# A change to a kernel

A Trainium2 kernel in raw Bass. Each change is traced through the code before it is run; then its result is given, and at the end why.

## The inputs

From the reference program:

~~~python
D_MODEL = 1024
BATCH = 1
SEQ = 128
DEPTH = 1
DEC_BATCH = 1
DEC_SEQ = 512
PAST_LEN = 128
GRID_W = 64
HR = 4
DK_R = 128
DV_R = 128
RET_CHUNK = 64
HG = 4
DK_G = 64
DV_G = 128
GATE_RANK = 16
GLA_TAU = 16.0
GLA_CHUNK = 16
MIX_W = HR * DV_R + HG * DV_G
IN_SIZES = (HR * DK_R, HR * DK_R, HR * DV_R, HR * DV_R,
            HG * DK_G, HG * DK_G, HG * DV_G, HG * DV_G,
            GATE_RANK, GATE_RANK)
IN_COLS = sum(IN_SIZES)
N_GROUPS = 4
EXPERTS_PER_GROUP = 8
N_EXPERTS = N_GROUPS * EXPERTS_PER_GROUP
TOP_K_INNER = 2
D_EXPERT = 256
ROPE_BASE = 10000.0
EPS = 1e-6
kernel_name = 'hybrid_retention_gla_hmoe_diffusion_step'
~~~

The reference program's inputs, by name, type and shape:

~~~text
x_prompt: float32 [1, 128, 1024]
x_sample: float32 [1, 512, 1024]
state_ret_fwd: float32 [1, 1, 4, 128, 128]
state_ret_bwd: float32 [1, 1, 4, 128, 128]
state_gla_fwd: float32 [1, 1, 4, 64, 128]
state_gla_bwd: float32 [1, 1, 4, 64, 128]
c: float32 [1, 1024]
c_ctx: float32 [1024]
w_ada: float32 [1, 1024, 6144]
b_ada: float32 [1, 6144]
norm1_w: float32 [1, 1024]
w_in: float32 [1, 1024, 3616]
ret_decay_fwd: float32 [1, 4]
ret_decay_bwd: float32 [1, 4]
ret_norm_w: float32 [1, 512]
gla_gate_w_fwd: float32 [1, 16, 256]
gla_gate_b_fwd: float32 [1, 256]
gla_gate_w_bwd: float32 [1, 16, 256]
gla_gate_b_bwd: float32 [1, 256]
gla_norm_w: float32 [1, 512]
w_out: float32 [1, 1024, 1024]
norm2_w: float32 [1, 1024]
router_group_w: float32 [1, 1024, 4]
router_group_b: float32 [1, 4]
router_expert_w: float32 [1, 1024, 32]
router_expert_b: float32 [1, 32]
expert_w_gate: float32 [1, 32, 1024, 256]
expert_w_up: float32 [1, 32, 1024, 256]
expert_w_down: float32 [1, 32, 256, 1024]
final_norm_w: float32 [1024]
~~~

## The kernel

This version passes the check below. Parts that the changes do not touch are left out, as marked.

~~~python
from contextlib import ExitStack
import concourse.bass as bass
from concourse import mybir
P = 128
D = 1024
KC = D // P
N_LAT = 512
N_CTX = 128
T = N_LAT + N_CTX
TILES = T // P
CTX = TILES - 1
LT = N_LAT // P
HEADS = 4
GLA_DK = 64
GRID_W = 64
RANK = 16
NE = 32
NG = 4
EPG = NE // NG
DE = 256
FC = DE // P
SLOTS = 64
MAX_OVER = 19
BLOCKS = NE + MAX_OVER
EARLY = 3
NOWHERE = 65536
EPS = 1e-6
ITEM = 256
UNIT = KC * ITEM
RING = 4
STRIP = N_LAT + N_LAT - P
LEVELS = [64, 32, 16, 8, 4, 2, 1]
LEV_TILES = [(0, 2), (2, 4), (4, 5)]
IN_COLS = 3616
WEIGHTS = 7
TOKS = 3
END_SLOT, PICK_SLOTS, OVER_SLOT = (NE - 7) % WEIGHTS, [(NE - 6) % WEIGHTS, (NE - 5) % WEIGHTS], (NE - 4) % WEIGHTS
IN_ITEMS = [("gq", 2048, 256), ("gk", 2304, 256), ("glr", 3584, 32),
# ... lines 39 to 41 left out
CARRY_AFTER = 12
LEVEL_AFTER = 4
C_IDENT, C_ROT, C_COS, C_SIN, C_MASK = 0, 128, 256, 768, 1280
C_ONES = C_MASK + 7 * P
C_TRI = C_ONES + P
C_IOTA = C_TRI + P
C_TOK = C_IOTA + 64 + 9
C_GAT = C_TOK + TILES
C_SCA = C_GAT + 2 * TILES
C_OUT = C_SCA + 2 * TILES
C_POS = C_OUT + 1
C_ONE = C_POS + 2
C_SEL = C_ONE + 1
C_END = C_SEL + 4
C_LOW = C_END
C_ALL = C_LOW + 32
R_RELF, R_RELB, R_TF, R_TB = 0, STRIP, 2 * STRIP, 2 * STRIP + N_LAT
R_END = 2 * STRIP + 2 * N_LAT
# ... lines 60 to 62 left out
ALU = mybir.AluOpType
ACT = mybir.ActivationFunctionType
AX = mybir.AxisListType.X
class Steps:
    def __init__(self, sem, order):
        self.sem, self.order, self.n = sem, list(order), 0
    def done(self, ins, key):
        assert self.order[self.n] == key, (self.order[self.n], key)
        self.n += 1
        ins.then_inc(self.sem, 1)
    def wait(self, eng, key):
        eng.wait_ge(self.sem, self.order.index(key) + 1)
def rots_after(i, c):
    seq = [(i, c) for i in range(3, 7) for c in range(2)] + [(7, 0)]
    return seq[seq.index((i, c)) - 1] if (i, c) in seq[1:] else None
def rest_after(i):
    return [0, 1] if i == 0 else [i + 1]
def combined_after(i):
    return {3: [], 4: rest_after(3) + rest_after(4)}.get(i, rest_after(i))
def sums_after(i):
    return {0: [], 2: [], 3: [2], 4: [3], 5: [4, 5]}.get(i, rest_after(i - 1))
SUMS_READ = {5: 0, 8: 1, 12: 2}
def turn(t):
    return [("xT", t, half) for half in range(2)]
def chunk(m, i):
    return [("ada", m, i)]
START = chunk(0, 0) + chunk(0, 1) + chunk(0, 2) + chunk(0, 3) + [("bT",)] + turn(0) + chunk(1, 0) + turn(1) + [("mT", 0)]
START += turn(2) + chunk(1, 1) + turn(3) + turn(4) + chunk(1, 2) + chunk(1, 3) + [("mT", 1)]
def plan_loads():
    loads = [("ada", m, i) for m in range(2) for i in range(4)]
    for i in range(len(IN_ITEMS)):
        loads += [("in", i)] + [("rest", r) for r in rest_after(i)]
    return loads + [("out", n) for n in range(D // ITEM)]
# ... lines 96 to 130 left out
def plan_outputs():
    order = [("o", "g", "ctx"), ("rs", "ctx"), ("rkT",), ("o", "g", 0), ("rs", 0, 0), ("rs", 0, 1), ("T", "g", "ctx"),
             ("o", "g", 1), ("rs", 0, 2), ("rs", 0, 3), ("T", "g", 0),
             ("o", "g", 2), ("rst", 0), ("rst", 1), ("T", "g", 1),
             ("o", "g", 3), ("T", "g", 2), ("o", "r", "ctx")] + [("rs", 1, s) for s in range(LT)]
    order += [("T", "g", 3), ("o", "r", 0)]
    for h in range(1, HEADS):
        order += [("rs", h + 1, s) for s in range(LT) if h + 1 < HEADS] + [("T", "r", "ctx" if h == 1 else h - 2), ("o", "r", h)]
    order += [("T", "r", 2), ("T", "r", 3)]
    return [(job, job[1:] if job[0] in "oT" else None) for job in order]
BLOCKS_OUT = [block for job, block in plan_outputs() if job[0] == "o"]
def build(nc, inp, outs):
# ... lines 143 to 146 left out
    JOBS, LOADS = plan_banks(), plan_loads()
# ... lines 148 to 150 left out
    with ExitStack() as ctx:
        def sb(name, shape, dt=F32):
            return ctx.enter_context(nc.sbuf_tensor(name, shape, dt))
        def sem(name):
            return ctx.enter_context(nc.semaphore(name))
        mod_raw = nc.dram_tensor("mod_sums", (2, 4 * D), F32).ap()
        mod_dram = nc.dram_tensor("mod_rows", (2, 6 * D), F32).ap()
        hn_dram = nc.dram_tensor("hn_rows", (T, D), F32).ap()
        ys_dram = nc.dram_tensor("pick_rows", (2 * T * 2, 512), F32).ap()
        x2_dram = nc.dram_tensor("x2_rows", (T, D), F32).ap()
        A = sb("qkv_gates_tables", [P, 9 * UNIT + D])
        Q, tail = A[:, 0:3 * KC * T], A[:, 3 * KC * T:3 * KC * T + 2 * UNIT]
        B = sb("weights_x_h", [P, 9 * UNIT])
        W, xf, H = B[:, 0:4 * UNIT], B[:, 4 * UNIT:4 * UNIT + TILES * D], B[:, 4 * UNIT + TILES * D:9 * UNIT]
        X = xf.rearrange("p (t c) -> p t c", t=TILES)
        G = sb("attention", [P, 5 * 4 * T])
# ... lines 167 to 178 left out
        S = sb("small", [P, 1000])
        at = [0]
        def small(*shape):
            n = 1
            for v in shape:
                n *= v
            ap = S[:, at[0]:at[0] + n]
            at[0] += n
            if len(shape) == 2:
                ap = ap.rearrange("p (a b) -> p a b", a=shape[0])
            if len(shape) == 3:
                ap = ap.rearrange("p (a b c) -> p a b c", a=shape[0], b=shape[1])
            return ap
# ... lines 192 to 246 left out
        exb = [A[:, n * 3 * UNIT:(n + 1) * 3 * UNIT] for n in range(3)] + [B[:, n * 3 * UNIT:(n + 1) * 3 * UNIT] for n in range(3)]
        exb += [G[:, 5 * D:11 * D]]
        exd = [v[:, 2 * UNIT:3 * UNIT].rearrange("p (j n) -> p j n", j=FC) for v in exb]
        exgu = [v[:, 0:2 * UNIT].rearrange("p (a k f) -> p a k f", a=2, k=KC) for v in exb]
        xg = [G[0:SLOTS, n * D:(n + 1) * D] for n in range(TOKS)]
        xte = [G[:, 3 * D + n * 512:3 * D + (n + 1) * 512].rearrange("p (k s) -> p k s", k=KC) for n in range(2)]
        yb = [G[:, 4 * D + n * 512:4 * D + (n + 1) * 512] for n in range(2)]
        e0 = 5 * 4 * T - 6 * P
        sil = [G[:, e0 + n * P:e0 + (n + 1) * P] for n in range(2)]
# ... lines 256 to 278 left out
        def scratch(area):
            used = [0]
            def take(*shape):
                n = 1
                for v in shape:
                    n *= v
                ap = area[:, used[0]:used[0] + n]
                used[0] += n
                assert used[0] <= area.shape[1]
                return ap if len(shape) == 1 else ap.rearrange("p (a b) -> p a b", a=shape[0]) if len(shape) == 2 else \
                    ap.rearrange("p (a b c) -> p a b c", a=shape[0], b=shape[1])
            return take
# ... lines 291 to 302 left out
        bank = [ctx.enter_context(nc.psum_tensor(f"bank{n}", [P, 512], F32)) for n in range(8)]
# ... lines 304 to 306 left out
        def where(job):
            n = job_at[job]
            return n % NB1, n // NB1
        def bk(job):
            return bank[where(job)[0]]
        def is_filled(eng, job):
            b, turn = where(job)
            eng.wait_ge(filled[b], turn + 1)
        def is_drained(eng, job):
            b, turn = where(job)
            eng.wait_ge(drained[b], turn + 1)
        def drains(ins, job):
            ins.then_inc(drained[where(job)[0]], 1)
# ... lines 320 to 333 left out
        NL = len(LEVELS)
# ... lines 335 to 365 left out
        for job, block in plan_outputs():
# ... lines 367 to 369 left out
            if job[0] == "o":
# ... lines 371 to 375 left out
                pool_order += [("rs", block)]
            elif job == ("rs", "ctx"):
                dve_order += ["cmask"]
            elif job == ("rkT",):
                dve_order += ["kdec"]
            elif job[0] == "rs" and job[2] == LT - 1:
                dve_order += [("rm", job[1])]
            if job == ("T", "r", 2):
# ... lines 384 to 411 left out
        def load_used(eng, n):
            load = LOADS[n]
            if load[0] == "ada":
# ... lines 415 to 417 left out
                else:
                    eng.wait_ge(filled[where(("mr",))[0]] if m == 0 else scale_summed, 1)
            elif load[0] == "rest":
                dve.wait(eng, ("acc", load[1]))
            elif load[0] == "in":
                name, _, w = IN_ITEMS[load[1]]
                is_filled(eng, ("v", load[1], CTX) if name in ("gv", "rv") else ("p", load[1], max(1, w // P) - 1, "ctx"))
            else:
                is_filled(eng, ("mix", CTX, load[1]))
        def load_ready(eng, n):
            eng.wait_ge(landed[n % RING], 16 * (n // RING + 1))
        gu_landed = [sem(f"gate_up_weights{n}_landed") for n in range(WEIGHTS)]
        dn_landed = [sem(f"down_weights{n}_landed") for n in range(WEIGHTS)]
        xg_landed = [sem(f"tokens{n}_landed") for n in range(TOKS)]
        xg_turned, xte_ready, gu_filled = sem("tokens_turned"), sem("tokens_ready"), sem("gate_up_filled")
        sil_ready, hid_ready, y_filled = sem("silu_ready"), sem("hidden_ready"), sem("expert_done")
        hid_turned, hidT_ready, y_ready = sem("hidden_turned"), sem("hidden_turned_ready"), sem("expert_rows_ready")
        ys_written = [sem(f"expert_rows_written{n}") for n in range(2)]
        x2_written, x2_written_late, x2_written_ctx = sem("x2_written"), sem("late_x2_written"), sem("context_x2_written")
        s_g2 = sem("g2_landed")
        ov_gu_landed, ov_dn_landed = sem("overflow_gate_up_landed"), sem("overflow_down_landed")
        idxc_set, sidxc_set = sem("slot_tokens_set"), sem("slot_rows_set")
        over_filled, over_slots = sem("overflow_slots_filled"), sem("overflow_slots_ready")
        turns_begun, gathers_begun, scatters_begun = sem("turns_begun"), sem("gathers_begun"), sem("scatters_begun")
        xe_landed, tokens_zero = sem("x2_rows_landed"), sem("tokens_zero")
        yp_landed = [sem(f"pick_rows{n}_landed") for n in range(TILES)]
        x3_ready, none_set = sem("x3_ready"), sem("zero_column_set")
        ss3_ready, ms3_ready, rs3_ready = sem("final_squares_ready"), sem("final_means_ready"), sem("final_roots_ready")
        yo_ready, yo_written, over_read = sem("final_ready"), sem("final_written"), sem("overflow_read")
        factors_ready, factors_begun = sem("row_factors_ready"), sem("row_factors_begun")
        block = ctx.enter_context(nc.Block())
        @block.sync
        def _(sp):
            for n in range(len(LOADS)):
                src, dst = w_src(n)
                if n >= RING:
                    load_used(sp, n - RING)
                sp.dma_start(dst, src).then_inc(landed[n % RING], 16)
            def load_gate(e, b, s):
                sp.dma_start(exb[b][:, 0:UNIT], ewg_v[bass.ds(e * P, P), :]).then_inc(s, 16)
            def load_up(e, b, s):
                sp.dma_start(exb[b][:, UNIT:2 * UNIT], ewu_v[bass.ds(e * P, P), :]).then_inc(s, 16)
            def load_gate_up(e, b, s):
                load_gate(e, b, s)
                load_up(e, b, s)
            def load_down(e, b, s):
                sp.dma_start(exd[b], ewd_v[bass.ds(e, 1)].rearrange("e (j p) n -> p (e j) n", p=P)).then_inc(s, 16)
            ewg_v = ewg.rearrange("a e (p k) f -> (a e p) (k f)", p=P)
            ewu_v = ewu.rearrange("a e (p k) f -> (a e p) (k f)", p=P)
            ewd_v = ewd.rearrange("a e f n -> (a e) f n")
            def mod_rows(m, dst):
                for cond in range(2):
                    sp.dma_start(dst[cond], mod_dram[cond:cond + 1, m * D:(m + 1) * D].partition_broadcast(P)).then_inc(s_bc, 16)
# ... lines 471 to 491 left out
            for e in range(3):
                load_gate_up(e, e, gu_landed[e])
                load_down(e, e, dn_landed[e])
            for cond, dst in enumerate((g2l, g2d)):
                for half in range(2):
                    sp.dma_start(dst[half * SLOTS:(half + 1) * SLOTS, :],
                                 mod_dram[cond:cond + 1, 5 * D + half * 512:5 * D + (half + 1) * 512].partition_broadcast(SLOTS)
                                 ).then_inc(s_g2, 16)
            out = [LOADS.index(("out", n)) for n in range(4)]
# ... lines 501 to 503 left out
            is_filled(sp, ("hT", 1, 1))
            load_up(4, 4, gu_landed[4])
            dve.wait(sp, ("hn", LT - 1))
            load_gate(6, 6, gu_landed[6])
            load_used(sp, out[0])
            load_gate(4, 4, gu_landed[4])
            sp.wait_ge(x2_written_late, 16 * 2)
            is_filled(sp, ("hT", LT - 1, 1))
            load_down(4, 4, dn_landed[4])
            load_used(sp, out[1])
            load_gate(3, 3, gu_landed[3])
            load_used(sp, out[2])
            load_up(3, 3, gu_landed[3])
            load_used(sp, out[3])
            load_down(3, 3, dn_landed[3])
            load_up(5, 5, gu_landed[5])
            load_down(5, 5, dn_landed[5])
            dve.wait(sp, ("hn", CTX))
            load_up(6, 6, gu_landed[6])
            load_down(6, 6, dn_landed[6])
            sp.wait_ge(x2_written_ctx, 16)
            is_filled(sp, ("hT", CTX, 1))
            load_gate(5, 5, gu_landed[5])
            for e in range(WEIGHTS, NE):
                b = e % WEIGHTS
                sp.wait_ge(gu_filled, e - WEIGHTS + 1)
                load_gate_up(e, b, gu_landed[b])
                sp.wait_ge(y_filled, e - WEIGHTS + 1)
                load_down(e, b, dn_landed[b])
            sp.wait_ge(y_filled, NE - WEIGHTS + 1)
            for t in range(TILES):
                sp.dma_start(xe[t], x2_dram[t * P:(t + 1) * P, :]).then_inc(xe_landed, 16)
            sp.dma_start(fnb, final_w.rearrange("(a n) -> a n", a=1).partition_broadcast(P)).then_inc(s_fin, 16)
            dve.wait(sp, "dest")
            n_over = sp.value_load(over[0:1, 0:1], min_val=0, max_val=MAX_OVER)
            with sp.If(n_over > 0):
                with sp.Fori(0, n_over) as i:
                    e = sp.value_load(over[0:1, bass.ds(i + 1, 1)], min_val=0, max_val=NE - 1)
                    sp.wait_ge(y_filled, NE + i)
                    load_gate_up(e, OVER_SLOT, ov_gu_landed)
                    load_down(e, OVER_SLOT, ov_dn_landed)
            sp.wait_ge(ys_written[0], n_over * 16 + 16 * (NE // 2))
# ... lines 546 to 559 left out
        def _(pool):
            chain = [0]
            def link(ins):
                chain[0] += 1
                ins.then_inc(pool_chain, 1)
                pool.wait_ge(pool_chain, chain[0])
# ... lines 566 to 570 left out
            def root(ap, key, rkey):
                dve.wait(pool, key)
                pool_done(nc.gpsimd.tensor_tensor(ap, ap, power[:, 0:ap.shape[1]], ALU.pow), rkey)
# ... lines 574 to 641 left out
            def scaled_queries(h):
                act.wait(pool, ("qtab", h))
                if h >= 1:
                    is_filled(pool, ("o", "r", h - 1))
                link(nc.gpsimd.tensor_tensor(qd[0], rqk[:, 0, h, 0:N_LAT], qtab[0], ALU.mult))
                pool_done(nc.gpsimd.tensor_tensor(qd[1], rqk[:, 0, h, 0:N_LAT], qtab[1], ALU.mult), ("qd", h))
# ... lines 648 to 654 left out
            def gather_rows(b, index):
                pool.indirect_dma_start(xg[b], None, hn_dram[:, :], bass.IndirectOffsetOnAxis(ap=index.bitcast(U32), axis=0),
                                        bounds_check=T - 1, oob_is_err=False).then_inc(xg_landed[b], 16)
            def scatter_rows(e, n, index):
                pool.wait_ge(y_ready, e + 1)
                pool.sem_inc(scatters_begun, 1)
                pool.indirect_dma_start(ys_dram[:, :], bass.IndirectOffsetOnAxis(ap=index.bitcast(U32), axis=0), yb[n], None,
                                        bounds_check=2 * T * 2 - 1, oob_is_err=False).then_inc(ys_written[n], 16)
            nc.gpsimd.memset(none[:, :], 0.0).then_inc(none_set, 1)
            for n in range(2):
# ... lines 665 to 682 left out
            with pool.If(n_over > 0):
                with pool.Fori(0, n_over) as i:
                    pool.wait_ge(xg_turned, NE + i)
                    pool.sem_inc(gathers_begun, 1)
                    nc.gpsimd.tensor_copy(idxc[0][:, :], idx[:, bass.ds(NE + i, 1)]).then_inc(idxc_set, 1)
                    pool.wait_ge(idxc_set, 1 + i)
                    pool.sem_inc(gathers_begun, 1)
                    gather_rows(NE % TOKS, idxc[0][:, :])
                    pool.wait_ge(y_ready, NE + i + 1)
                    pool.sem_inc(scatters_begun, 1)
                    nc.gpsimd.tensor_copy(sidxc[0][:, :], sidx[:, bass.ds(NE + i, 1)]).then_inc(sidxc_set, 1)
                    pool.wait_ge(sidxc_set, 1 + i)
                    scatter_rows(NE + i, 0, sidxc[0][:, :])
# ... lines 696 to 699 left out
        def _(sc):
            chain = [0]
            def link(ins):
                chain[0] += 1
                ins.then_inc(act_chain, 1)
                sc.wait_ge(act_chain, chain[0])
# ... lines 706 to 718 left out
            def turned_half(t):
                job = ("xT", t, 0)
                is_filled(sc, job)
                drains(f(hT[:, 0:4, t * P:(t + 1) * P], bk(job)[:, :].rearrange("p (k t) -> p k t", k=4), ACT.Copy), job)
# ... lines 723 to 742 left out
            def query_tables(h):
                if h == 0:
                    dve.wait(sc, "qkB")
                else:
                    pool_s.wait(sc, ("qd", h - 1))
                link(f(qtab[0], tft[0], ACT.Exp, scale=lg[:, 0, h:h + 1]))
                act.done(f(qtab[1], tft[1], ACT.Exp, scale=lg[:, 1, h:h + 1]), ("qtab", h))
            def read_sums(q):
                sc.wait_ge(mod_summed, 4 * q + 4)
                if q:
                    sc.wait_ge(s_sums, 32 * q)
                act.done(f(mrow, mod_ps[:, :], ACT.Copy), ("mrow", q))
                act.wait(sc, ("mrow", q))
                for a in range(2):
                    sc.dma_start(mod_raw[a:a + 1, q * D:(q + 1) * D].rearrange("a (r c n) -> (a c) r n", c=2, n=P),
                                 mrow[64 * a:64 * a + 64:32, :].rearrange("c (r n) -> c r n", n=P)).then_inc(s_sums, 16)
# ... lines 759 to 868 left out
            def hn_out(t):
                dve.wait(sc, ("hn", t))
                sc.dma_start(hn_dram[t * P:(t + 1) * P, :].rearrange("t d -> t d"), hn[t % 2]).then_inc(s_hnw[t % 2], 16)
                sc.dma_start(x2_dram[t * P:(t + 1) * P, :], X[:, t, :]).then_inc(x2_written if t < 2 else x2_written_late if t < LT else x2_written_ctx, 16)
            def turned_rows(t):
                for half in range(2):
                    job = ("hT", t, half)
                    is_filled(sc, job)
                    if t >= 1:
                        is_filled(sc, ("lg", t - 1))
                    drains(f(hnT[:, 4 * half:4 * half + 4, :], bk(job)[:, :].rearrange("p (k t) -> p k t", k=4), ACT.Copy), job)
# ... lines 880 to 889 left out
            dve.wait(sc, ("x2", CTX, 3))
            act.done(f(spare[:, 3 * ITEM:], X[:, CTX, 3 * ITEM:], ACT.Square, accum_out=ss[:, CTX:CTX + 1]), ("ss2", CTX))
            turned_rows(CTX)
            hn_out(CTX)
            is_filled(sc, ("lg", CTX))
            sc.wait_ge(none_set, 1)
            for e in range(TOKS):
                f(xg[e], none[0:SLOTS, 0:1].to_broadcast([SLOTS, D]), ACT.Copy).then_inc(tokens_zero, 1)
            dve.wait(sc, "diffs")
            act.done(f(rdiff, rdiff, ACT.Exp), "rexp")
            def turned_tokens(e, n, free):
                sc.wait_ge(xg_turned, e + 1)
                if free is not None:
                    sc.wait_ge(gu_filled, free)
                f(xte[n], bank[n][:, :].rearrange("p (k s) -> p k s", k=KC), ACT.Copy).then_inc(xte_ready, 1)
            def silu(e, n, free):
                sc.wait_ge(gu_filled, e + 1)
                if free is not None:
                    sc.wait_ge(hid_ready, free)
                f(sil[n], bank[2 + n][:, 0:P], ACT.Silu).then_inc(sil_ready, 1)
            for h in range(2):
                sc.wait_ge(s_hnw[h], 16 * (3 - h))
            turned_tokens(0, 0, None)
            dve.wait(sc, "dest")
            silu(0, 0, None)
            turned_tokens(1, 1, None)
            for e in range(NE - 1):
                silu(e + 1, (e + 1) % 2, e if e else None)
                if e + 2 < NE:
                    turned_tokens(e + 2, e % 2, e + 1)
            n_over = sc.value_load(over[0:1, 0:1], min_val=0, max_val=MAX_OVER)
            with sc.If(n_over > 0):
                with sc.Fori(0, n_over) as i:
                    turned_tokens(NE + i, 0, NE + i)
                    silu(NE + i, 0, NE + i)
            for t in range(TILES):
                sc.wait_ge(x3_ready, t + 1)
                f(yp[t][:, D:2 * D], xe[t], ACT.Square, accum_out=ss[:, t:t + 1]).then_inc(ss3_ready, 1)
        @block.vector
        def _(dv):
            chain = [0]
            def link(ins):
                chain[0] += 1
                ins.then_inc(dve_chain, 1)
                dv.wait_ge(dve_chain, chain[0])
            v = nc.vector
            def mean_square(out, total, n):
                return v.tensor_scalar(out, total, 1.0 / n, EPS, ALU.mult, ALU.add)
            dv.wait_ge(s_ident, 32)
            def turned_half(t):
                job = ("xT", t, 1)
                is_filled(dv, job)
                drains(v.tensor_copy(hT[:, 4:KC, t * P:(t + 1) * P], bk(job)[:, :].rearrange("p (k t) -> p k t", k=4)), job)
            def modulation(m):
                job = ("mT", m)
                is_filled(dv, job)
                ins = v.tensor_tensor(mcol[:, 2 * m:2 * m + 2], bk(job)[:, 0:2 * KC].rearrange("p (k a) -> p a k", a=2),
                                      bcol[:, m:m + 1].to_broadcast([P, 2, KC]), ALU.add)
                drains(ins, job)
# ... lines 949 to 973 left out
            for t in range(TILES):
                is_drained(dv, ("xT", t, 0))
                is_drained(dv, ("xT", t, 1))
            for a, (part, lo, hi) in enumerate((("lat", 0, N_LAT), ("ctx", N_LAT, T))):
                for k in range(0, KC, 2):
                    dve.done(v.tensor_scalar(hT[:, k, lo:hi], hT[:, k, lo:hi], mcol[:, 2 + a, k:k + 1], mcol[:, a, k:k + 1],
                                             ALU.mult, ALU.add), ("hT", k, part))
            def level_scores(n):
                for m, (t0, t1) in enumerate(LEV_TILES):
# ... lines 983 to 1089 left out
            def pieces(b):
                return bk(("o", *b))[:, :].rearrange("p (a e) -> p a e", a=4)
            def centre(b):
                job, n = ("o", *b), BLOCKS_OUT.index(b)
                is_filled(dv, job)
                if n >= 2:
                    is_filled(dv, ("T", *BLOCKS_OUT[n - 2]))
                link(v.tensor_reduce(st1, pieces(b), AX, ALU.add))
                link(v.tensor_scalar(st1, st1, 1.0 / P, None, ALU.mult))
                dve.done(v.tensor_tensor(onorm[n % 2][:, :, :], pieces(b), st1.unsqueeze(2).to_broadcast([P, 4, P]), ALU.subtract),
                         ("cen", b))
                drains(v.memset(marks[:, n:n + 1], 0.0), job)
            def squares(b):
                act.wait(dv, ("sq", b))
                if BLOCKS_OUT.index(b):
                    dve.wait(dv, ("on", BLOCKS_OUT[BLOCKS_OUT.index(b) - 1]))
                link(v.tensor_reduce(st2, sq, AX, ALU.add))
                dve.done(mean_square(st2, st2, P), ("ms", b))
            def scaled(b):
                pool_s.wait(dv, ("rs", b))
                n = BLOCKS_OUT.index(b)
                o, roots = onorm[n % 2][:, :, :], st2.unsqueeze(2).to_broadcast([P, 4, P])
                if b[0] == "g":
                    if n >= 2:
                        is_filled(dv, ("T", *BLOCKS_OUT[n - 2]))
                    dve.done(v.tensor_tensor(o, pieces(b), roots, ALU.mult), ("on", b))
                    drains(v.memset(marks[:, n:n + 1], 0.0), ("o", *b))
                else:
                    dve.done(v.tensor_tensor(o, o, roots, ALU.mult), ("on", b))
# ... lines 1119 to 1192 left out
            def logits(t):
                job = ("lg", t)
                is_filled(dv, job)
                drains(v.scalar_tensor_tensor(lgt[:, t, :], bk(job)[:, 0:36], rstd[:, t:t + 1], logit_bias[:, int(t == CTX)],
                                              ALU.mult, ALU.add), job)
            def rows(x, t0, t1):
                return x[:, t0:t1]
            def group_max(x, m, eq, i, t0, t1, n):
                low = kiota[:, C_LOW - C_IOTA:C_LOW - C_IOTA + n].unsqueeze(1).to_broadcast([P, t1 - t0, n])
                up = kiota[:, 0:n].unsqueeze(1).to_broadcast([P, t1 - t0, n])
                m, eq, i = rows(m, t0, t1), rows(eq, t0, t1), rows(i, t0, t1)
                link(v.tensor_reduce(m, x, AX, ALU.max))
                link(v.tensor_tensor(eq, x, m.unsqueeze(2).to_broadcast([P, t1 - t0, n]), ALU.is_equal))
                link(v.scalar_tensor_tensor(eq, eq, -100.0, up, ALU.mult, ALU.add))
                link(v.tensor_reduce(i, eq, AX, ALU.min))
                link(v.tensor_tensor(eq, low, i.unsqueeze(2).to_broadcast([P, t1 - t0, n]), ALU.is_equal))
# ... lines 1209 to 1213 left out
            gat = kiota[:, C_GAT - C_IOTA:C_GAT - C_IOTA + 2 * TILES].rearrange("p (k t) -> p k t", k=2)
            def choose(t0, t1, part):
                nt = t1 - t0
                shape = [P, nt, NG, EPG]
                def by_group(x):
                    return rows(x, t0, t1).unsqueeze(3).to_broadcast(shape)
                def by_expert(x):
                    return rows(x, t0, t1).unsqueeze(2).to_broadcast(shape)
# ... lines 1222 to 1243 left out
            pick_p = rsmall(2, TILES)
            def place_picks(t0, t1, part):
                job, nt = ("pos", part), t1 - t0
                is_filled(dv, job)
                place = bk(job)[:, 0:nt * NE].rearrange("p (t e) -> p t e", e=NE).unsqueeze(1).to_broadcast([P, 2, nt, NE])
                link(v.tensor_tensor(products[:, :, t0:t1], hot[:, :, t0:t1], place, ALU.mult))
                link(v.tensor_reduce(pick_p[:, :, t0:t1], products[:, :, t0:t1], AX, ALU.add))
                ins = v.tensor_tensor(oh_slot[:, :, t0:t1], kiota[:, 0:SLOTS].unsqueeze(1).unsqueeze(1).to_broadcast([P, 2, nt, SLOTS]),
                                      pick_p[:, :, t0:t1].unsqueeze(3).to_broadcast([P, 2, nt, SLOTS]), ALU.is_equal)
                if part:
                    dve.done(ins, "onehots")
                else:
                    drains(ins, job)
# ... lines 1257 to 1309 left out
            def spread(x, n):
                return x.unsqueeze(3).to_broadcast([P, 2, TILES, n])
# ... lines 1312 to 1318 left out
            is_filled(dv, job)
            dve.done(v.tensor_scalar(idx[:, 0:NE], bk(job)[0:SLOTS, 0:NE], float(NOWHERE), None, ALU.add), "idx")
            drains(v.tensor_scalar(den, p2, 1.0, None, ALU.add), job)
            is_drained(dv, job)
# ... lines 1323 to 1347 left out
            link(v.tensor_reduce(q, pick_steps, AX, ALU.add))
            link(v.scalar_tensor_tensor(pick_p, q, -float(SLOTS), pick_p, ALU.mult, ALU.add))
            link(v.tensor_tensor(oh_slot, kiota[:, 0:SLOTS].unsqueeze(1).unsqueeze(1).to_broadcast([P, 2, TILES, SLOTS]),
                                 spread(pick_p, SLOTS), ALU.is_equal))
            link(v.tensor_tensor(products, hot, ov_at.unsqueeze(1).unsqueeze(1).to_broadcast([P, 2, TILES, NE]), ALU.mult))
            link(v.tensor_reduce(over_at, products, AX, ALU.add))
# ... lines 1354 to 1373 left out
            def overflow_slots():
                dv.wait_ge(over_filled, 1)
                blocks = slice(NE, BLOCKS)
                v.tensor_scalar(idx[:, blocks], bank[5][0:SLOTS, 0:MAX_OVER], float(NOWHERE), None, ALU.add)
                v.tensor_scalar(ctxslot[:, blocks], bank[5][:, 32:32 + MAX_OVER], float(4 * N_LAT - NOWHERE), None, ALU.is_ge)
                v.tensor_scalar(sidx[:, blocks], bank[5][:, 32:32 + MAX_OVER], out, None, ALU.add)
                v.tensor_copy(wslot[:, blocks], bank[5][:, 32 + MAX_OVER:32 + 2 * MAX_OVER]).then_inc(over_slots, 1)
            def hidden(e, n, free):
                dv.wait_ge(sil_ready, e + 1)
                if free is not None:
                    dv.wait_ge(hid_turned, free)
                v.tensor_tensor(hid[n], sil[n], bank[2 + n][:, P:2 * P], ALU.mult).then_inc(hid_ready, 1)
            def hidden_columns(e, n, free):
                dv.wait_ge(hid_turned, e + 1)
                if free is not None:
                    dv.wait_ge(y_filled, free)
                v.tensor_copy(hidT[n], bank[6 + n][:, 0:P].rearrange("p (j s) -> p j s", j=FC)).then_inc(hidT_ready, 1)
            def link_over(ins, count):
                ins.then_inc(over_read, 1)
                dv.wait_ge(over_read, count)
                dv.sem_inc(factors_begun, 1)
            def row_factors(e, n, is_ctx):
                v.scalar_tensor_tensor(g2s[n], g2d, is_ctx, g2l, ALU.mult, ALU.add).then_inc(factors_ready, 1)
            def expert_rows(e, n, written, weight):
                dv.wait_ge(factors_ready, e + 1)
                dv.wait_ge(y_filled, e + 1)
                if written is not None:
                    dv.wait_ge(ys_written[n], written)
                v.scalar_tensor_tensor(yb[n], bank[4 + n][:, :], weight, g2s[n], ALU.mult, ALU.mult).then_inc(y_ready, 1)
            for h in range(2):
                dv.wait_ge(s_hnw[h], 16 * (3 - h))
            hidden(0, 0, None)
            hidden_columns(0, 0, None)
            row_factors(0, 0, ctxslot[:, 0:1])
            for e in range(NE):
                if e + 1 < NE:
                    hidden(e + 1, (e + 1) % 2, e if e else None)
                expert_rows(e, e % 2, 16 * (e // 2) if e >= 2 else None, wslot[:, e:e + 1])
                if e == 0:
                    overflow_slots()
                if e + 1 < NE:
                    hidden_columns(e + 1, (e + 1) % 2, e if e else None)
                    row_factors(e + 1, (e + 1) % 2, ctxslot[:, e + 1:e + 2])
            n_over = dv.value_load(over[0:1, 0:1], min_val=0, max_val=MAX_OVER)
            with dv.If(n_over > 0):
                with dv.Fori(0, n_over) as i:
                    hidden(NE + i, 0, NE + i)
                    hidden_columns(NE + i, 0, NE + i)
                    link_over(v.tensor_copy(st1[:, 0:1], ctxslot[:, bass.ds(NE + i, 1)]), 2 * i + 1)
                    link_over(v.tensor_copy(st1[:, 1:2], wslot[:, bass.ds(NE + i, 1)]), 2 * i + 2)
                    row_factors(NE + i, 0, st1[:, 0:1])
                    expert_rows(NE + i, 0, 16 * (NE // 2) + 16 * i, st1[:, 1:2])
            dv.wait_ge(s_fin, 16)
            def mean_squares(t):
                dv.wait_ge(ss3_ready, t + 1)
                mean_square(rstd[:, t:t + 1], ss[:, t:t + 1], D).then_inc(ms3_ready, 1)
            def final_rows(t):
                dv.wait_ge(rs3_ready, t + 1)
                v.scalar_tensor_tensor(xe[t], xe[t], rstd[:, t:t + 1], fnb, ALU.mult, ALU.mult).then_inc(yo_ready, 1)
# ... lines 1433 to 1446 left out
        def _(te):
            order = [0]
            def starts(job):
                assert JOBS[order[0]] == job, (JOBS[order[0]], job)
                order[0] += 1
                b, turn = where(job)
                if turn:
                    te.wait_ge(drained[b], turn)
                return bank[b]
            def fills(ins, job):
                ins.then_inc(filled[where(job)[0]], 1)
            mm, tr = nc.tensor.matmul, nc.tensor.transpose
            def keep_warm(n):
                for _ in range(n):
                    mm(mod_ps[:, :].rearrange("p (a c) -> p a c", a=4), ident[:, :], ident[:, :].unsqueeze(1).to_broadcast([P, 4, P]),
                       start=True, stop=True)
            mr = [starts(("mr",)), mod_ps]
            act.wait(te, "cS32")
            for job in START:
                if job[0] == "ada":
# ... lines 1467 to 1474 left out
                    if i < 3:
                        ins.then_inc(ada_used, 1)
                    elif m == 0:
                        fills(ins, ("mr",))
                    else:
                        ins.then_inc(scale_summed, 1)
                elif job[0] == "bT":
                    te.wait_ge(s_ident, 32)
                    te.wait_ge(s_row, 16 * 2)
                    ps = starts(job)
                    fills(tr(ps[:, 0:3 * KC], modr[0:3 * KC, :], ident[0:3 * KC, 0:3 * KC]), job)
                elif job[0] == "xT":
                    _, t, half = job
                    if half == 0:
# ... lines 1489 to 1506 left out
            def other_modulations(r):
                dve.wait(te, ("acc", r))
                if r == 0:
                    pool_s.wait(te, ("rs0", CTX))
                if r and r % 4 == 0:
                    act.wait(te, ("mrow", r // 4 - 1))
                for a in range(2):
                    for c in range(2):
                        j = 2 * a + c
                        ins = mm(mod_ps[32 * j:32 * j + 32, (r % 4) * P:(r % 4 + 1) * P], ones_c,
                                 macc[r % 2][:, a, c * P:(c + 1) * P], start=True, stop=True)
                ins.then_inc(mod_summed, 1)
            def rotate(i, c):
                job = ("rot", i, c)
                is_drained(te, ("p", i, c, "lat"))
                if (i, c) == (3, 0):
                    te.wait_ge(s_tail, 32)
                ps = starts(job)
                fills(mm(ps[:, :], rot_m, raw[(2 * (i - 3) + c) % 2], start=True, stop=True), job)
            def columns_ready(k, part):
                (act if k % 2 else dve).wait(te, ("hT", k, part))
            for i, (name, _, w) in enumerate(IN_ITEMS):
                n = LOADS.index(("in", i))
# ... lines 1530 to 1602 left out
            def first_mix(n, chunks):
                wt = ring[LOADS.index(("out", n)) % RING].rearrange("p (k c) -> p k c", k=KC)
                for k in chunks:
                    ins = mm(first[n][:, 0:ITEM], hT[:, k, 0:P], wt[:, k, :], start=(k == 4), stop=(k == 3))
                return ins
# ... lines 1608 to 1687 left out
            def turn_rows(t):
                for half in range(2):
                    dve.wait(te, ("x2", t) if t < CTX else ("x2", t, 2 * half + 1))
                    ps = starts(("hT", t, half))
                    for k in range(4 * half, 4 * half + 4):
                        ins = tr(ps[:, (k % 4) * P:(k % 4 + 1) * P], X[:, t, k * P:(k + 1) * P], ident[:, :])
                    fills(ins, ("hT", t, half))
            def logits(t):
                dve.wait(te, "rtm")
                ps = starts(("lg", t))
                for half in range(2):
                    is_drained(te, ("hT", t, half))
                    for k in range(4 * half, 4 * half + 4):
                        ins = mm(ps[:, 0:36], hnT[:, k, :], rtm[int(t == CTX)][:, k, :], start=(k == 0), stop=(k == KC - 1))
                fills(ins, ("lg", t))
            def mix(t, n):
                ld = LOADS.index(("out", n))
                load_ready(te, ld)
                wt = ring[ld % RING].rearrange("p (k c) -> p k c", k=KC)
                ps = starts(("mix", t, n))
                for k in range(KC):
                    ins = mm(ps[:, 0:ITEM], hT[:, k, t * P:(t + 1) * P], wt[:, k, :], start=(k == 0), stop=(k == KC - 1))
                fills(ins, ("mix", t, n))
# ... lines 1711 to 1724 left out
            turn_rows(CTX)
            def counts(ps, t0, t1, s, last):
                n = t1 - t0
                return mm(ps[:, 0:n * NE].rearrange("p (t e) -> p t e", e=NE), kones, oo[:, s].unsqueeze(1).to_broadcast([P, n, NE]),
                          start=False, stop=last)
            dve.wait(te, ("OO", 0))
            ps = starts(("pos", 0))
            mm(ps[:, 0:EARLY * NE], ktri, oo[:, 0:EARLY].rearrange("p t e -> p (t e)"), start=True, stop=False)
            for s in range(EARLY - 1):
                ins = counts(ps[:, (s + 1) * NE:], s + 1, EARLY, s, s == EARLY - 2)
# ... lines 1735 to 1738 left out
            for s in range(EARLY):
                mm(ps[:, 0:(n + 1) * NE].rearrange("p (t e) -> p t e", e=NE), kones, oo[:, s].unsqueeze(1).to_broadcast([P, n + 1, NE]),
                   start=(s == 0), stop=False)
            keep_warm(3)
            dve.wait(te, ("OO", 1))
            mm(ps[:, 0:n * NE], ktri, oo[:, EARLY:].rearrange("p t e -> p (t e)"), start=False, stop=False)
            for s in range(EARLY, TILES):
                ins = counts(ps[:, (s + 1 - EARLY) * NE:], s + 1, TILES + 1, s, s == CTX)
# ... lines 1747 to 1750 left out
            for n in range(2 * TILES):
                k, t = n // TILES, n % TILES
                ins = mm(ps[0:SLOTS, 0:NE], oh_slot[:, k, t], gat_hot[:, k, t], start=(n == 0), stop=(n == 2 * TILES - 1))
            fills(ins, ("idx",))
            dve.wait(te, "rowhots")
            ps = starts(("sidx",))
            for n in range(2 * TILES):
                k, t = n // TILES, n % TILES
                for half in range(2):
                    ins = mm(ps[half * SLOTS:(half + 1) * SLOTS, 0:2 * NE], oh_slot[:, k, t], sca_w_hot[:, k, t],
                             start=(n == 0), stop=(n == 2 * TILES - 1))
            fills(ins, ("sidx",))
# ... lines 1763 to 1765 left out
            keep_warm(4)
            def turn_tokens(e, n, b, gathered, free):
                te.wait_ge(xg_landed[b], gathered)
                if free is not None:
                    te.wait_ge(xte_ready, free)
                te.sem_inc(turns_begun, 1)
                for k in range(KC):
                    ins = tr(bank[n][:, k * SLOTS:(k + 1) * SLOTS], xg[b][:, k * P:(k + 1) * P], ident[0:SLOTS, 0:SLOTS])
                ins.then_inc(xg_turned, 1)
            def gate_up(e, n, b, free):
                te.wait_ge(xte_ready, e + 1)
                if free is not None:
                    te.wait_ge(hid_ready, free)
                for k in range(KC):
                    for j in range(FC):
                        ins = mm(bank[2 + n][j * SLOTS:(j + 1) * SLOTS, 0:2 * P], xte[n][:, k, :],
                                 exgu[b][:, :, k, j * P:(j + 1) * P], start=(k == 0), stop=(k == KC - 1))
                ins.then_inc(gu_filled, 1)
            def turn_hidden(e, n, free):
                te.wait_ge(hid_ready, e + 1)
                if free is not None:
                    te.wait_ge(hidT_ready, free)
                tr(bank[6 + n][:, 0:P], hid[n], ident[:, :]).then_inc(hid_turned, 1)
            def down(e, n, b, free):
                te.wait_ge(hidT_ready, e + 1)
                if free is not None:
                    te.wait_ge(y_ready, free)
                for j in range(FC):
                    for half in range(2):
                        ins = mm(bank[4 + n][half * SLOTS:(half + 1) * SLOTS, :], hidT[n][:, j, :],
                                 exd[b][:, j, half * 512:(half + 1) * 512], start=(j == 0), stop=(j == FC - 1))
                ins.then_inc(y_filled, 1)
            turn_tokens(0, 0, 0, 16, None)
            te.wait_ge(gu_landed[0], 32)
            gate_up(0, 0, 0, None)
            turn_tokens(1, 1, 1, 16, None)
            dve.wait(te, "overhots")
            for n in range(2 * TILES):
                k, t = n // TILES, n % TILES
                mm(bank[5][0:SLOTS, 0:MAX_OVER], oh_slot[:, k, t], over_rhs[:, n, 0:MAX_OVER],
                   start=(n == 0), stop=(n == 2 * TILES - 1))
            for n in range(2 * TILES):
                k, t = n // TILES, n % TILES
                for half in range(2):
                    ins = mm(bank[5][half * SLOTS:(half + 1) * SLOTS, 32:32 + 2 * MAX_OVER], oh_slot[:, k, t],
                             over_rhs[:, n, MAX_OVER:], start=(n == 0), stop=(n == 2 * TILES - 1))
            ins.then_inc(over_filled, 1)
            turn_hidden(0, 0, None)
            for e in range(NE):
                n = e + 1
                if n < NE:
                    te.wait_ge(gu_landed[n % WEIGHTS], 32 * (n // WEIGHTS + 1))
                    gate_up(n, n % 2, n % WEIGHTS, e if e else None)
                    if n + 1 < NE:
                        turn_tokens(n + 1, e % 2, (n + 1) % TOKS, 16 * ((n + 1) // TOKS + 1), n)
                te.wait_ge(dn_landed[e % WEIGHTS], 16 * (e // WEIGHTS + 1))
                if e == 1:
                    te.wait_ge(over_slots, 1)
                down(e, e % 2, e % WEIGHTS, e - 1 if e >= 2 else None)
                if n < NE:
                    turn_hidden(n, n % 2, e if e else None)
            dve.wait(te, "dest")
            n_over = te.value_load(over[0:1, 0:1], min_val=0, max_val=MAX_OVER)
            with te.If(n_over > 0):
                with te.Fori(0, n_over) as i:
                    turn_tokens(NE + i, 0, NE % TOKS, 16 * (NE // TOKS + 1) + 16 * i, NE + i)
                    te.wait_ge(ov_gu_landed, 32 * i + 32)
                    te.wait_ge(xte_ready, NE + 1 + i)
                    for k in range(KC):
                        for j in range(FC):
                            ins = mm(bank[2][j * SLOTS:(j + 1) * SLOTS, 0:2 * P], xte[0][:, k, :],
                                     exgu[OVER_SLOT][:, :, k, j * P:(j + 1) * P], start=(k == 0), stop=(k == KC - 1))
                    ins.then_inc(gu_filled, 1)
                    turn_hidden(NE + i, 0, NE + i)
                    te.wait_ge(ov_dn_landed, 16 * i + 16)
                    down(NE + i, 0, OVER_SLOT, NE + i)
def host_constants():
# ... lines 1843 to 1847 left out
    half, quarter = P // 2, P // 4
# ... lines 1849 to 1867 left out
    c[:, C_IOTA:C_IOTA + 64] = np.arange(64)
    c[:, C_IOTA + 64:C_IOTA + 73] = SLOTS * np.arange(1, 10)
    c[:, C_TOK:C_TOK + TILES] = np.arange(P)[:, None] + P * np.arange(TILES)
    tok = c[:, C_TOK:C_TOK + TILES]
    for k in range(2):
        c[:, C_GAT + k * TILES:C_GAT + (k + 1) * TILES] = tok - NOWHERE
        c[:, C_SCA + k * TILES:C_SCA + (k + 1) * TILES] = 4 * tok + 2 * k - NOWHERE
    c[:, C_OUT] = NOWHERE + np.arange(P) // SLOTS
    c[:, C_POS] = np.arange(P)
    c[:, C_POS + 1] = P - 1 - np.arange(P)
    for half in range(2):
# ... lines 1879 to 1888 left out
_INS = ["x_prompt", "x_sample", "state_ret_fwd", "state_ret_bwd", "state_gla_fwd", "state_gla_bwd", "c", "c_ctx",
# ... lines 1890 to 1893 left out
_OUTS = [(1, N_CTX, D), (1, N_LAT, D), (1, 1, HEADS, P, P), (1, 1, HEADS, P, P), (1, 1, HEADS, GLA_DK, P),
         (1, 1, HEADS, GLA_DK, P)]
def kernel(**inputs):
    import numpy as np
    import concourse.bacc as bacc
    from concourse.bass_utils import run_bass_kernel_spmd
    nc = bacc.Bacc("TRN2", target_bir_lowering=False, num_devices=1)
    arrays, ins = {}, []
    given = [(name, np.ascontiguousarray(inputs[name])) for name in _INS]
    for name, a in given + list(zip(("consts", "rconsts"), host_constants())):
        arrays[f"in_{name}"] = a
        ins.append(nc.dram_tensor(f"in_{name}", a.shape, mybir.dt.from_np(a.dtype), kind="ExternalInput").ap())
    outs = [nc.dram_tensor(f"out_{i}", shape, F32, kind="ExternalOutput").ap() for i, shape in enumerate(_OUTS)]
# ... lines 1907 to 1910 left out
~~~

## The check

Each version is built for the chip and then run in the instruction-level simulator with its race detector on. The run must end, and the outputs must be finite and agree with the reference within bounds. A version can fail by a data race, a semaphore race, a deadlock, NaN or inf, wrong values, a read of memory that it has not written, or a refusal by the build. The simulator fills memory that was never written with NaN and refuses most reads of bytes that still belong to an earlier tile. The race detector takes semaphore waits and drains, with what follows from them, as order. Queue order serves between TensorE's matmuls and transposes, except in the row-tile case below; on another engine it does not order a compute instruction's write after an earlier compute instruction's read, whatever the distance. It also counts as data races, when nothing orders them, two engines on one PSUM bank and 32-partition quadrant, reads included; two matmuls from different row tiles of one tiling mode into one bank and quadrant; and two Pool instructions in which different Q7 cores both read or both write the same 16 partitions, the cores being counted from each operand's start partition. A wait on an engine's compute instruction covers its earlier compute instructions. Most reads of SBUF or PSUM bytes last written under another tensor's name are refused, padding included.

## Change 1, to the kernel above

~~~diff
--- before.py
+++ after.py
@@ -435,6 +435,8 @@
         ys_written = [sem(f"expert_rows_written{n}") for n in range(2)]
         x2_written, x2_written_late, x2_written_ctx = sem("x2_written"), sem("late_x2_written"), sem("context_x2_written")
         s_g2 = sem("g2_landed")
+        last_gate_landed, last_up_landed = sem("last_gate_landed"), [sem(f"last_up{n}_landed") for n in range(2)]
+        last_gate_filled = sem("last_gate_filled")
         ov_gu_landed, ov_dn_landed = sem("overflow_gate_up_landed"), sem("overflow_down_landed")
         idxc_set, sidxc_set = sem("slot_tokens_set"), sem("slot_rows_set")
         over_filled, over_slots = sem("overflow_slots_filled"), sem("overflow_slots_ready")
@@ -527,7 +529,13 @@
             for e in range(WEIGHTS, NE):
                 b = e % WEIGHTS
                 sp.wait_ge(gu_filled, e - WEIGHTS + 1)
-                load_gate_up(e, b, gu_landed[b])
+                if e < NE - 1:
+                    load_gate_up(e, b, gu_landed[b])
+                else:
+                    load_gate(e, b, last_gate_landed)
+                    for n in range(2):
+                        part = slice(n * UNIT // 2, (n + 1) * UNIT // 2)
+                        sp.dma_start(exb[b][:, UNIT:2 * UNIT][:, part], ewu_v[bass.ds(e * P, P), part]).then_inc(last_up_landed[n], 16)
                 sp.wait_ge(y_filled, e - WEIGHTS + 1)
                 load_down(e, b, dn_landed[b])
             sp.wait_ge(y_filled, NE - WEIGHTS + 1)
@@ -902,11 +910,14 @@
                 if free is not None:
                     sc.wait_ge(gu_filled, free)
                 f(xte[n], bank[n][:, :].rearrange("p (k s) -> p k s", k=KC), ACT.Copy).then_inc(xte_ready, 1)
-            def silu(e, n, free):
-                sc.wait_ge(gu_filled, e + 1)
+            def silu(e, n, free, last=False):
+                if last:
+                    sc.wait_ge(last_gate_filled, 1)
+                else:
+                    sc.wait_ge(gu_filled, e + 1)
                 if free is not None:
                     sc.wait_ge(hid_ready, free)
-                f(sil[n], bank[2 + n][:, 0:P], ACT.Silu).then_inc(sil_ready, 1)
+                f(sil[n], bank[0 if last else 2 + n][:, 0:P], ACT.Silu).then_inc(sil_ready, 1)
             for h in range(2):
                 sc.wait_ge(s_hnw[h], 16 * (3 - h))
             turned_tokens(0, 0, None)
@@ -914,7 +925,7 @@
             silu(0, 0, None)
             turned_tokens(1, 1, None)
             for e in range(NE - 1):
-                silu(e + 1, (e + 1) % 2, e if e else None)
+                silu(e + 1, (e + 1) % 2, e if e else None, e + 1 == NE - 1)
                 if e + 2 < NE:
                     turned_tokens(e + 2, e % 2, e + 1)
             n_over = sc.value_load(over[0:1, 0:1], min_val=0, max_val=MAX_OVER)
@@ -1406,9 +1417,12 @@
             hidden_columns(0, 0, None)
             row_factors(0, 0, ctxslot[:, 0:1])
             for e in range(NE):
-                if e + 1 < NE:
+                if e + 1 < NE - 1:
                     hidden(e + 1, (e + 1) % 2, e if e else None)
                 expert_rows(e, e % 2, 16 * (e // 2) if e >= 2 else None, wslot[:, e:e + 1])
+                if e + 1 == NE - 1:
+                    dv.wait_ge(gu_filled, NE)
+                    hidden(e + 1, (e + 1) % 2, e)
                 if e == 0:
                     overflow_slots()
                 if e + 1 < NE:
@@ -1781,6 +1795,12 @@
                         ins = mm(bank[2 + n][j * SLOTS:(j + 1) * SLOTS, 0:2 * P], xte[n][:, k, :],
                                  exgu[b][:, :, k, j * P:(j + 1) * P], start=(k == 0), stop=(k == KC - 1))
                 ins.then_inc(gu_filled, 1)
+            def last_products(n, b, a, k0, k1):
+                for k in range(k0, k1):
+                    for j in range(FC):
+                        ins = mm(bank[2 + n if a else 0][j * SLOTS:(j + 1) * SLOTS, a * P:(a + 1) * P], xte[n][:, k, :],
+                                 exgu[b][:, a, k, j * P:(j + 1) * P], start=(k == 0), stop=(k == KC - 1))
+                return ins
             def turn_hidden(e, n, free):
                 te.wait_ge(hid_ready, e + 1)
                 if free is not None:
@@ -1813,7 +1833,12 @@
             turn_hidden(0, 0, None)
             for e in range(NE):
                 n = e + 1
-                if n < NE:
+                if n == NE - 1:
+                    te.wait_ge(last_gate_landed, 16)
+                    te.wait_ge(xte_ready, n + 1)
+                    te.wait_ge(hid_ready, e)
+                    last_products(n % 2, n % WEIGHTS, 0, 0, KC).then_inc(last_gate_filled, 1)
+                elif n < NE:
                     te.wait_ge(gu_landed[n % WEIGHTS], 32 * (n // WEIGHTS + 1))
                     gate_up(n, n % 2, n % WEIGHTS, e if e else None)
                     if n + 1 < NE:
@@ -1822,6 +1847,11 @@
                 if e == 1:
                     te.wait_ge(over_slots, 1)
                 down(e, e % 2, e % WEIGHTS, e - 1 if e >= 2 else None)
+                if n == NE - 1:
+                    for half in range(2):
+                        te.wait_ge(last_up_landed[half], 16)
+                        ins = last_products(n % 2, n % WEIGHTS, 1, half * KC // 2, (half + 1) * KC // 2)
+                    ins.then_inc(gu_filled, 1)
                 if n < NE:
                     turn_hidden(n, n % 2, e if e else None)
             dve.wait(te, "dest")
~~~

### Trace

1. The hunks, in diff order, with NE = 32, WEIGHTS = 7, KC = 8, FC = 2, UNIT = 2048.
- Semaphores: adds `last_gate_landed`, `last_up_landed[0..1]` and `last_gate_filled`.
- SP loads: for e = 31 (slot b = 3) the gate weights signal `last_gate_landed`. The up weights go in two halves to `last_up_landed[n]`, and `gu_landed[3]` is no longer raised.
- ACT `silu`: gains `last`. It then waits on `last_gate_filled` and reads `bank[0]` instead of `bank[3]`.
- ACT loop: passes `last` at e + 1 = 31.
- DVE loop: `hidden(31)` moves behind `expert_rows(30)`, with an extra wait `gu_filled >= 32`.
- PE: `last_products`, writing bank 0 (a = 0) or bank 3 columns 128:256 (a = 1).
- PE loop before `down(30)`: gate products only.
- PE loop after `down(30)`: up products in two halves, then `gu_filled` becomes 32.

2. SP loads, e = 31. `sp.wait_ge(gu_filled, e - WEIGHTS + 1)` waits for 25, so `gate_up(24)` has completed. Slot 3 held experts 3, 10, 17 and 24, so its gate and up parts are free. For the halves, `part` is 0:1024 and then 1024:2048. `exgu` views 0:2·UNIT as (a, k, f) with f = 256, so the up region's first 1024 columns are k = 0..3 and the rest are k = 4..7. The source `ewu_v` has columns (k f) in the same order. Both sides are [128, 1024], contiguous in the last dimension, and inside SBUF and DRAM. Each semaphore receives one increment of 16, met by waits of 16. The Trainium skill's page on DMA says only the full 16 means the data landed, and each piece has its own semaphore. This closes.

3. Does anything still wait for `gu_landed[3]` to reach 160? The PE wait `32 * (n // WEIGHTS + 1)` for n = 31 would be 160, but it sits in the `elif`, and `n == NE - 1` takes the first branch. For n = 24 it waits for 128, supplied by experts 3, 10, 17 and 24. The overflow loop uses `ov_gu_landed`. No waiter is stranded.

4. PE trip e = 30, gate. The waits are `last_gate_landed` 16, `xte_ready` 32 and `hid_ready` 30. Is bank 0 free? Bank 0 took the transposes of even experts, the last being `turn_tokens(30, 0, ...)`, issued at e = 28. ACT reads it in `turned_tokens(30, 0, ...)`, which is `xte_ready` number 31. The wait for 32 covers that read as well, since ACT raises 32 after it. `turn_tokens(31)` uses bank 1. Skipping the nested `turn_tokens(n + 1)` loses nothing, as n + 1 = 32 failed its test already. Bank 0 is free and `xte[1]` holds expert 31's tokens.

5. Accumulation in bank 0. For each j the output is partitions 64j:64j+64, columns 0:128. j = 0 touches quadrants 0 and 1, and j = 1 touches quadrants 2 and 3. `start=(k == 0)` clears the bits of its own quadrants only, so the interleaved j groups do not disturb each other. The rhs is `exgu[3][:, 0, k, j*P:(j+1)*P]`, [128, 128], against out [64, 128], with lhsT [128, 64]. The shapes are legal, and k = 7 stops. `last_gate_filled` sits on the final matmul, and matmuls complete in program order.

6. PE up products. The output is `bank[3][..., 128:256]`. The first half runs k = 0..3 with start at k = 0, and the second runs k = 4..7 with stop at 7. Between the halves only a wait stands, so no other `start` hits bank 3 and the sum survives. Who last read bank 3? `silu(29)` and `hidden(29)`. The `hid_ready >= 30` wait at the gate covers `hidden(29)`, which itself waited for `sil_ready >= 30`. Nothing else touches bank 3: `down(30)` writes bank 4, and the transposes of hidden rows write banks 6 and 7. The start on bank 3 clears bits only, and its columns 0:128 are not read for expert 31.

7. ACT `silu(31, 1, 30, True)`. It waits for `last_gate_filled >= 1` and `hid_ready >= 30`, then reads bank 0 columns 0:128 on all 128 partitions, all freshly written. `sil[1]` was last read by `hidden(29)`, which `hid_ready` 30 covers. May PE write bank 0 during this read? The next bank 0 writer is the overflow `turn_tokens(32, 0, ...)`, whose own wait `xte_ready >= 32` says nothing about `silu(31)`. But PE reaches it only after `turn_hidden(31)`, which waits for `hid_ready >= 32`. `hidden(31)` waits for `sil_ready >= 32`, which is `silu(31)`'s completion. The chain orders them.

8. DVE. At e = 29, `e + 1 < NE - 1` is 30 < 31, so `hidden(30)` runs as before. At e = 30 the first test is false; `expert_rows(30)` runs, then `gu_filled >= 32`, then `hidden(31, 1, 30)`. At e = 31 neither test holds, so hidden(31) runs exactly once. Its bank 3 columns 128:256 need the up sum: the silu signal no longer implies it, but the `gu_filled` wait does. `hid[1]` was last read by `turn_hidden(29)`, covered by `hid_turned >= 30`.

9. Did a same-engine write-after-read depend on the old position of `hidden(31)`? `row_factors(31)` overwrites `g2s[1]`, read by `expert_rows(29)`. Before it, `hidden_columns(31)` waits for `hid_turned >= 32`. That follows `hid_ready` 32 from `hidden(31)`, which stands after `expert_rows(29)` and now also after `expert_rows(30)`. The cover has grown. `expert_rows(30)` itself writes `yb[0]` behind `ys_written[0] >= 240`, and reads `g2s[0]` behind `factors_ready >= 31`.

10. Is there a cycle? PE's `down(30)` needs `hidT_ready` 31, from `hidden_columns(30)` in DVE trip 29, whose `hid_turned` 31 comes from PE trip 29. It also needs `y_ready >= 29`. Then `y_filled` 31 lets `expert_rows(30)` go. PE does the up products needing only DMAs, raises `gu_filled` to 32, and waits in `turn_hidden(31)` for `hid_ready` 32. DVE supplies it from `gu_filled` and `sil_ready`. ACT needs only the gate. SP issues the expert 31 loads behind counts 25. No edge points back: had `hidden(31)` stayed in front of `expert_rows(30)`, it would merely have waited longer.

11. Other readers of `gu_filled`: `turned_tokens(31)` needs 30, given by `gate_up(29)`. Overflow `turned_tokens(32)` needs 32, and `silu(32)` needs 33. All increments come from PE in order, so counts stay unambiguous. `y_filled` 31 no longer implies that expert 31's up products are done. SP's printed reuse after 26 touches the end buffers of slot 4, held by expert 25, and overflow loads into slot 0 wait for `y_filled >= 32`. The buffers for `xe`, `fnb` and `yp` are defined in lines left out. The slot constants put them at 4, 5 and 6, not slot 3. `down(31)` still waits for `dn_landed[3]` 160, fed by five down loads.

12. Four more semaphores are taken; the total cannot be formed from the printed lines. The Trainium skill gives 256 per core, and the printed names stay far below that. No SBUF or PSUM space is added.

13. Weighing: no fault was met. The riskiest new access is the silu read of bank 0 beside reuse of that bank. It is closed before by `te.wait_ge(xte_ready, n + 1)` and afterwards by `te.wait_ge(hid_ready, e + 1)` in `turn_hidden`. The next riskiest, the DVE read of bank 3, is closed by `dv.wait_ge(gu_filled, NE)`. The forecast is that the version passes; what remains open is the unseen placement of the final buffers and the semaphore total.

Verdict before the run: it passes the check (chance of passing: 91 in 100).

### Result

The version passed the check. It also gave the right result on a Trainium2 chip.

## Why change 1 passed

A near version failed with a data race:

~~~text
PsumBankConflict: PSUM bank conflict (core 0): Activation READ(bank3) and the earlier PE WRITE(bank3) both use PSUM bank 3, partitions 0-31, and nothing orders them: the earlier instruction is PE instruction #2344 and engine Activation is only synchronized with PE instructions through #2335.
Prior Instruction I-6472 :  PE Matmult out=[dt.float32@bank3_set+128:[[512, 64], [1, 128]]] in=[dt.float32@weights_x_h_set+2560:[[18432, 128], [1, 128]], dt.float32@attention_set+3712:[[12800, 128], [1, 64]]] start_tensor_calc=False stop_tensor_calc=False tile_size=(128, 64) tile_position=(0, 0) 
[cut]
~~~

From that version to this one:

~~~diff
--- before.py
+++ after.py
@@ -918,5 +918,5 @@
                 if free is not None:
                     sc.wait_ge(hid_ready, free)
-                f(sil[n], bank[2 + n][:, 0:P], ACT.Silu).then_inc(sil_ready, 1)
+                f(sil[n], bank[0 if last else 2 + n][:, 0:P], ACT.Silu).then_inc(sil_ready, 1)
             for h in range(2):
                 sc.wait_ge(s_hnw[h], 16 * (3 - h))
@@ -1799,5 +1799,5 @@
                 for k in range(k0, k1):
                     for j in range(FC):
-                        ins = mm(bank[2 + n][j * SLOTS:(j + 1) * SLOTS, a * P:(a + 1) * P], xte[n][:, k, :],
+                        ins = mm(bank[2 + n if a else 0][j * SLOTS:(j + 1) * SLOTS, a * P:(a + 1) * P], xte[n][:, k, :],
                                  exgu[b][:, a, k, j * P:(j + 1) * P], start=(k == 0), stop=(k == KC - 1))
                 return ins
~~~

The change lets ACT compute the last SiLU from the gate product while PE still adds up products for the same expert. `last_gate_filled` orders `silu` only behind the gate matmuls. The up matmuls are issued after `down(30)`, and no printed wait orders them against that read. Disjoint columns would not separate the two. The rule comes from the check's text and the Trainium skill's PSUM page: two engines must not be on one bank and 32-partition quadrant at once, whatever the columns.

Two lines keep them apart. `bank[2 + n if a else 0]` puts the gate in bank 0 and the up product in bank 3, and `bank[0 if last else 2 + n]` makes ACT read bank 0. The near version differs in exactly these lines. Its message names an ACT read of bank3 and a PE write at `bank3_set+128` with both start and stop False. The operands at `weights_x_h_set+2560` and `attention_set+3712` work out to slot 3, up part, k = 2, j = 0.

Bank 0 is free. `te.wait_ge(xte_ready, n + 1)` waits for 32, past ACT's read of the expert 30 transposes. DVE reads bank 3 only behind `dv.wait_ge(gu_filled, NE)`.

The trace in hindsight. The forecast was right. Steps 4, 7 and 8 carried it: bank 0 is free before the gate matmuls, ACT reads it there, and DVE waits for `gu_filled` 32. Steps 5 to 7 put the gate in bank 0 and the up product in bank 3, but no step says that this split is what keeps ACT's read from meeting PE's up matmuls. Step 11 is false in "`dn_landed[3]` 160": the wait is 16 * (31 // 7 + 1) = 80, and five down loads at 16 give 80. Step 11 also rested on left-out lines for `xe`, `fnb` and `yp`, and step 12 could not form the semaphore total. The build and both passing runs settle these doubts for this version.

To carry over. When one PSUM result is split so that another engine may read the first part while TensorE still produces the second, check that the parts lie in different banks or quadrants, since different columns of one bank and quadrant still conflict. Check too that the borrowed bank's last reader is waited for.
